# A change to a kernel

A Trainium2 kernel in raw Bass. Each change is traced through the code before it is run; then its result is given, and at the end why.

## The inputs

From the reference program:

~~~python
D_MODEL = 1024
BATCH = 1
SEQ = 256
DEPTH = 2
HEAD_DIM = 64
N_HEADS_A = 8
N_HEADS_B = 8
N_KV_B = 2
GQA_GROUP = N_HEADS_B // N_KV_B
DILATED_BRANCHES = ((128, 1), (512, 4), (2048, 16))
SWA_WINDOW = 128
BLK = 128
ROPE_THETA = 10000.0
D_FF = 3584
N_EXPERTS = 8
TOP_K = 2
RMS_EPS = 1e-5
WIDTH_A = N_HEADS_A * HEAD_DIM
WIDTH_B = N_HEADS_B * HEAD_DIM
KV_WIDTH_B = N_KV_B * HEAD_DIM
MIX_WIDTH = WIDTH_A + WIDTH_B
IN_SIZES = (WIDTH_A, WIDTH_A, WIDTH_A, WIDTH_B, KV_WIDTH_B, KV_WIDTH_B)
IN_WIDTH = sum(IN_SIZES)
IN_SPLITS = tuple(int(c) for c in np.cumsum(IN_SIZES)[:-1])
N_DENSE = (DEPTH + 1) // 2
N_MOE = DEPTH // 2
DEPTH_2 = 1
CTX_LEN = 256
GRID_W = 64
N_HEADS = 8
D_ATTN = N_HEADS * 2 * HEAD_DIM
D_HYENA = D_MODEL
SHORT_CONV = 3
FILTER_EMB = 33
FILTER_ORDER = 64
DECAY_TARGET = 1e-2
FAST_DECAY_PCT = 0.3
SLOW_DECAY_PCT = 1.5
D_FF_2 = 2816
Q_BLOCK = 128
N_MOD = 9
N_PROJ = 3 * D_HYENA + 3 * D_ATTN + 2 * D_MODEL
EPS = 1e-6
_drawn_inputs = setup_inputs
def setup_inputs(seed=0):
    out = dict(first_inputs(seed))
    for name, value in second_inputs(seed + 1).items():
        if name != "x":
            out[name + "_2"] = value
    return out
def setup_inputs(seed=0):
    import zlib
    import numpy as np
    out = dict(_drawn_inputs(seed))
    spreads = {}
    factors = {'mix_norm_a': 3.757,
     'mix_norm_b': 3.913,
     'sinks': 4.783,
     'ffn_norm': 3.191,
     'final_norm': 2.795,
     'b_ada_2': 3.733,
     'norm_g_2': 4.8,
     'hy_conv_b_2': 36.881,
     'filt_b1_2': 4.479,
     'filt_b2_2': 4.377,
     'filt_b3_2': 3.135,
     'filt_freq_2': 8.0,
     'lambda_k1_2': 24.632,
     'subln_g_2': 64.0,
     'lambda_q2_2': 3.835,
     'lambda_k2_2': 6.613}
    for name, (base, spread) in spreads.items():
        noise = np.random.default_rng([zlib.crc32(name.encode()), seed]).standard_normal(out[name].shape)
        drawn = base * np.exp(spread * noise) if base else spread * noise
        out[name] = jnp.asarray(drawn.astype(out[name].dtype))
    for name, factor in factors.items():
        out[name] = (out[name] * factor).astype(out[name].dtype)
    return out
~~~

## The kernel

This version passes the check below. Parts that the changes do not touch are left out, as marked.

~~~python
import math
from contextlib import ExitStack
import numpy as np
import concourse.bass as bass
from concourse import mybir
F32 = mybir.dt.float32
F32R = mybir.dt.float32r
I32 = mybir.dt.int32
U32 = mybir.dt.uint32
ALU = mybir.AluOpType
ACT = mybir.ActivationFunctionType
X = mybir.AxisListType.X
P = 128
SEQ = 256
D = 1024
KC = D // P
TILES = SEQ // P
# ... lines 18 to 23 left out
BW = 512
FB = 256
NB1 = FF // FB
NB2 = FF2 // FB
NADA = 9 * D // BW
# ... lines 29 to 36 left out
def shape_constants():
    L = SEQ
    parts = {}
    parts["ident"] = np.eye(P)
# ... lines 41 to 71 left out
    tt = t[:, None]
# ... lines 73 to 109 left out
def build(nc, t, out, AT1, N1, AT2, N2):
    ctx = ExitStack()
    with ctx:
# ... lines 113 to 118 left out
        hT = sb("hT", [P, KC, SEQ])
        hcT = sb("hcT", [P, KC, SEQ])
        xn = sb("xn", [P, TILES, D])
        ringA = sb("ringA", [P, 2, KC, BW])
        ringB = sb("ringB", [P, 2, FB // P, D])
# ... lines 124 to 128 left out
        modT = sb("modT", [P, 6, KC, 2])
        adaS = sb("adaS", [P, 3, 2, KC])
        cT = sb("cT", [P, KC, 32])
        arow = sb("arow", [P, 2, BW])
        sinkr = sb("sinkr", [P, 2, 8])
        rout = sb("rout", [P, KC, NE])
        sg = sb("sg", [P, 2, FB])
        hh = sb("hh", [P, 2, FB])
# ... lines 137 to 149 left out
        with nc.sbuf_tensor("arena", [P, AR_N], F32) as arena:
            pass
        with nc.sbuf_tensor("xs", [P, 2, KC, SEQ], F32R) as xs:
            pass
        SHARED = 2 * KC * P + TILES * P * 3 + TILES * NE
        sb("below", [P, SHARED])
        xgs = sb("xgs", [P, 2, KC, P], F32R)
        As = sb("As", [P, 2, 2, KC // 2, BW], F32R)
        Bs = sb("Bs", [P, FB // P, 2, D], F32R)
        hds = sb("hds", [P, 2, 2, FB // P, P], F32R)
# ... lines 160 to 173 left out
        S = [ar(11776, 4, 384), ar(16896, 4, 384)]
        PT = ar(13312, 4, 384)
        O = ar(14848, TILES, D)
        xgT = ar(0, KC, P)
# ... lines 178 to 189 left out
        x0T, uT = ar(H0, KC, SEQ), ar(H0 + 2048, KC, SEQ)
# ... lines 191 to 195 left out
        qT2 = ar(6144 + 256, KC, SEQ)
        kT2 = ar(8192 + 256, KC, 2 * SEQ)
# ... lines 198 to 204 left out
        def kv_dst(tt, n, cols):
            return kraw[:, tt, n * BW:n * BW + cols] if n < 2 else V2[:, tt, (n - 2) * BW:(n - 2) * BW + cols]
# ... lines 207 to 209 left out
        ps = ctx.enter_context(nc.psum_tensor("ps", [P, 8, 512], F32))
# ... lines 211 to 216 left out
        ident = k1("ident")
# ... lines 218 to 223 left out
        tile_done = sem("tile_done")
# ... lines 225 to 229 left out
        nrm_std, nrm_xn, nt_tp, nt_act, nt_dve = (sem(n) for n in ("nrm_std", "nrm_xn", "nt_tp", "nt_act", "nt_dve"))
        pj_act, pj_dve = sem("pj_act"), sem("pj_dve")
        silu_done, h_ready, tp_done, hdT_ready, down_done, acc_free = (sem(n) for n in ("silu_done", "h_ready", "tp_done", "hdT_ready", "down_done", "acc_free"))
        A_high, A_split = sem("A_high"), sem("A_split")
        B_high, B_low = sem("B_high"), sem("B_low")
        hd_high = sem("hd_high")
# ... lines 236 to 253 left out
        A_LANDED, TILES_THROUGH, landed, through = [], [], [[0, 0], [0, 0]], 0
# ... lines 255 to 263 left out
        def proj(name, nb, tiles=2, by="both"):
# ... lines 265 to 267 left out
            ja += {"both": nb * tiles // 2, "act": nb * tiles, "dve": 0}[by]
            jd += {"both": nb * tiles // 2, "dve": nb * tiles, "act": 0}[by]
        def ffn(name, nb, times=1):
# ... lines 271 to 302 left out
        call = {n: i for i, n in enumerate(NORMS)}
        XR = {n: i + 1 for i, n in enumerate(["out0", "dense", "out1", "moe", "final", "ff0c", "ff0x", "mixer", "ff1"])}
        SQ = {n: i + 1 for i, n in enumerate(["attn0", "mix0", "ffn0", "attn1", "mix1", "ff0c", "ffn1", "final", "ff0x", "ff0c_out", "mixc",
                                              "ff0x_out", "mixx", "wo_out", "ff1", "ff1_out"])}
        COL_OF = {m: j for j, m in enumerate((0, 1, 3, 4, 6, 7))}
# ... lines 308 to 314 left out
        def pairs(eng, nb, first=0, straight=False):
            lo, hi = first // 2, nb // 2
            if straight:
                for n in range(2 * lo, 2 * hi):
                    yield n, n // 2, n % 2
            elif hi - lo > 1:
                with eng.Fori(lo, hi) as i:
                    for u in range(2):
                        yield i * 2 + u, i, u
            elif hi - lo == 1:
                for u in range(2):
                    yield 2 * lo + u, lo, u
            if nb % 2:
                yield nb - 1, nb // 2, 0
        def blocks(eng, nb, body, head=1):
            m = (nb - 1) // 2
            for i in range(head):
                body(i, 0, False)
                body(i, 1, False)
            with eng.Fori(head, m) as i:
                body(i, 0, False)
                body(i, 1, False)
            for n in range(2 * m, nb):
# ... lines 338 to 343 stand in the diff
            return not isinstance(v, int) or v > 0
        def emptied(p, i, u, tt):
            T = p["tiles"]
            if p["by"] == "both":
                return (pj_act, i * T + (T // 2 * u + tt // 2 + 1 + p["ja"])) if tt % 2 == 0 else (pj_dve, i * T + (T // 2 * u + tt // 2 + 1 + p["jd"]))
            if p["by"] == "act":
                return pj_act, i * (2 * T) + (T * u + tt + 1 + p["ja"])
            return pj_dve, i * (2 * T) + (T * u + tt + 1 + p["jd"])
        class Chain:
            def __init__(self, eng, sm):
                self.eng, self.sm, self.n = eng, sm, 0
            def done(self, ins):
                ins.then_inc(self.sm, 1)
                self.n += 1
                self.eng.wait_ge(self.sm, self.n)
        block = ctx.enter_context(nc.Block())
        @block.sync
        def _(sp):
            w2d = lambda ap: ap.rearrange("(k p) n -> p k n", p=P)
            def half_free(a, h):
                if a - 2 in SPLIT:
                    sp.wait_ge(A_split, 2 * SPLIT[a - 2] + h + 1)
                elif h == 0:
                    sp.wait_ge(A_lo_free, a - 1)
                else:
                    sp.wait_ge(tile_done, TILES_THROUGH[a - 2])
            def load_A(a, n, w, width=BW, first=0):
                v = w2d(w)
                for h in range(2):
# ... lines 373 to 375 left out
                    sp.dma_start(ringA[:, a % 2, sl, 0:width], v[:, sl, bass.ds(n * BW + first, width)]).then_inc(A_full[a % 2][h], 16)
# ... lines 377 to 379 left out
            def load_ffn(p, wg, wu, wd, e=0):
                nb = p["nb"]
                vd = wd.rearrange("(k p) n -> p k n", p=P)
                def A(n, i, u):
                    a0 = p["a"] + u
                    for h in range(2):
                        if isinstance(i, int) and i == 0 and a0 - 2 not in SPLIT:
                            half_free(a0, h)
                        else:
                            sp.wait_ge(A_split, e * (2 * nb) + i * 4 + (2 * (p["q"] + u) - 3 + h))
                        sl = slice(4 * h, 4 * h + 4)
                        sp.dma_start(ringA[:, a0 % 2, sl, 0:FB], w2d(wg)[:, sl, bass.ds(n * FB, FB)]).then_inc(A_full[a0 % 2][h], 16)
                        sp.dma_start(ringA[:, a0 % 2, sl, FB:BW], w2d(wu)[:, sl, bass.ds(n * FB, FB)]).then_inc(A_full[a0 % 2][h], 16)
# ... lines 393 to 417 left out
            def load_experts(p, wg, wu, wd):
                nb = p["nb"]
                def A(e, i, u):
                    n, a0 = i * 2 + u, p["a"] + u
                    g, up = wg(e), wu(e)
                    for h in range(2):
                        if isinstance(e, int) and isinstance(i, int) and i == 0:
                            half_free(a0, h)
                        else:
                            sp.wait_ge(A_split, e * (2 * nb) + i * 4 + (2 * (p["q"] + u) - 3 + h))
                        sl = slice(4 * h, 4 * h + 4)
                        sp.dma_start(ringA[:, a0 % 2, sl, 0:FB], w2d(g)[:, sl, bass.ds(n * FB, FB)]).then_inc(A_full[a0 % 2][h], 16)
                        sp.dma_start(ringA[:, a0 % 2, sl, FB:BW], w2d(up)[:, sl, bass.ds(n * FB, FB)]).then_inc(A_full[a0 % 2][h], 16)
# ... lines 431 to 463 left out
            for l in range(2):
                wi = t["w_in"][l * D:(l + 1) * D, :]
                p = ph[f"in{l}"]
                for n in range(5):
                    load_A(p["a"] + n, n, wi, FB if n == 4 else BW)
# ... lines 469 to 488 left out
            for n, nm in enumerate(("filt_b1_2", "filt_b2_2", "filt_b3_2", "filt_freq_2")):
# ... lines 490 to 494 left out
            sp.wait_ge(i_used, KC)
            for n, nm in enumerate(("lambda_q1_2", "lambda_k1_2", "lambda_q2_2", "lambda_k2_2")):
# ... lines 497 to 510 left out
        def _(pe):
            mm = nc.tensor.matmul
            tr = nc.tensor.transpose
            def norm(c):
                for k in range(KC):
# ... lines 516 to 520 left out
                    for tt in range(TILES):
                        last = tr(ps[:, 2 + k % 2, tt * P:(tt + 1) * P], xn[:, tt, k * P:(k + 1) * P], ident)
# ... lines 523 to 526 left out
            def project(p, lhs, bank=lambda u, tt: 4 + 2 * u + tt, last_cols=BW, between=None):
                nb, T = p["nb"], p["tiles"]
                if p["ja"]:
                    pe.wait_ge(pj_act, p["ja"])
                    pe.wait_ge(pj_dve, p["jd"])
                for n, i, u in pairs(pe, nb, straight=not p["ja"]):
                    a0 = p["a"] + u
                    cols = last_cols if nb % 2 and isinstance(n, int) and n == nb - 1 else BW
                    for tt in range(T):
                        if not (isinstance(n, int) and n < 2):
                            pe.wait_ge(*emptied(p, i - 1, u, tt))
                        for k in range(KC):
                            if tt == 0 and k % 4 == 0:
                                pe.wait_ge(A_full[a0 % 2][k // 4], i * 16 + A_LANDED[a0])
                            m = mm(ps[:, bank(u, tt), 0:cols], lhs(tt, k), ringA[:, a0 % 2, k, 0:cols], start=k == 0, stop=k == KC - 1)
                            if tt == T - 1 and k == 3:
                                m.then_inc(A_lo_free, 1)
                        m.then_inc(tile_done, 1)
                    if between and n == 0:
                        between()
            def feed(p, lhs, T, e=0, ready=None, xsm=None, after=None, head=1, leads=True, drains=True):
# ... lines 548 to 587 stand in the diff
                                for half in range(2):
                                    m = mm(ps[:, 4 + 2 * tt + half, :], hds[:, buf, l, q, :], Bs[:, q, r, half * 512:(half + 1) * 512],
                                           start=first and q == 0 and n == 0, stop=q == 1 and n == 2, skip_group_check=True)
                        m.then_inc(down_done, 2 // T)
                def body(i, u, last):
                    lead = leads and isinstance(i, int) and i == 0 and u == 0
                    prev = (i, 0) if u else (i - 1, 1)
                    gu(i, u, 0)
                    if not lead:
                        turn(*prev)
                    gu(i, u, 1)
                    if not lead:
                        down(*prev)
                    if after and isinstance(i, int):
                        after(2 * i + u)
                    if last and drains:
                        turn(i, u)
                        down(i, u)
                blocks(pe, nb, body, head)
            moe = ph["moe"]
            def gather(e):
                pe.wait_ge(sel_ready, e + 1)
                if not isinstance(e, int) or e >= 2:
                    pe.wait_ge(added, 2 * e - 2)
                for half in range(2):
                    for k in range(4):
                        for tt in range(TILES):
                            o = (4 * half + k) * P
                            last = mm(ps[:, 6 + half, k * P:(k + 1) * P], xn[:, tt, o:o + P], sel[:, tt, :], start=tt == 0, stop=tt == TILES - 1)
                    last.then_inc(gathered, 1)
            def scatter(e, tt):
                if tt == 0:
                    pe.wait_ge(selgT_ready, e + 1)
                    pe.wait_ge(acc_free, e + (moe["f"] + 1))
                    if not isinstance(e, int) or e < NE - 1:
                        pe.wait_ge(xg_ready, 2 * e + 4)
                if tt or isinstance(e, int) and e == NE - 1:
                    pe.wait_ge(added, 2 * e + tt)
                for half in range(2):
                    last = mm(ps[:, 6 + half, :], selgT[:, tt, :], ye[:, half * 512:(half + 1) * 512], start=True, stop=True)
                last.then_inc(mixed_back, 1)
            def expert(e):
                first, final = isinstance(e, int) and e == 0, isinstance(e, int) and e == NE - 1
                def after(n):
                    if n in (2, 3) and not first:
                        scatter(e - 1, n - 2)
                    if n == NB1 - 2:
                        pe.wait_ge(selg_ready, e + 1)
                        for tt in range(TILES):
                            last = tr(ps[:, 3, tt * P:(tt + 1) * P], selg[:, tt, :], ident)
# ... lines 638 to 641 left out
            def spread_row(n):
                m, half = n // 2, n % 2
                pe.wait_ge(row_copied, n + 1)
                if m in COL_OF:
# ... lines 646 to 648 left out
                    for k in range(4):
                        last = mm(ps[:, 1, 2 * k:2 * k + 2], arow[:, n % 2, k * P:(k + 1) * P], both_rows, start=True, stop=True)
                    last.then_inc(spread, 1)
                else:
                    for q, (g, who) in enumerate(GATE_OF[m]):
                        pe.wait_ge(spread_copied, units_before(n) + q)
                        mm(ps[:, 1, :], k1("pick")[:, who * P:(who + 1) * P], arow[:, n % 2, :], start=True, stop=True).then_inc(spread, 1)
            def modulation(l, j):
# ... lines 657 to 662 left out
                for k in range(KC):
# ... lines 664 to 666 left out
                    m = mm(ps[q:q + 32, 1, :], cT[:, k, :], ringA[:, a0 % 2, k, :], start=k < 4, stop=k >= 4)
                    if k == 3:
                        m.then_inc(A_lo_free, 1)
                m.then_inc(tile_done, 1)
            def heads(l):
# ... lines 672 to 676 left out
                def turn_heads(c):
# ... lines 678 to 681 left out
                    for tt in range(TILES):
                        last = tr(ps[:, qk_bank(c), tt * P:(tt + 1) * P], qr[:, tt, c * P:(c + 1) * P], ident)
                    last.then_inc(qt_tp, 1)
                def scores(g):
# ... lines 686 to 688 left out
                    for j in range(4):
                        cq, ck, o, _ = head(4 * g + j)
                        mm(ps[:, 4 + j, 0:P], qkT[o:o + HD, cq, 0:P], qkT[o:o + HD, ck, 0:P], start=True, stop=True)
                        last = mm(ps[:, 4 + j, P:384], qkT[o:o + HD, cq, P:SEQ], qkT[o:o + HD, ck, :], start=True, stop=True)
                    last.then_inc(sc_done, 1)
                def turn_weights(g):
                    gi = 4 * l + g
                    pe.wait_ge(e_ready, gi + 1)
                    for j in range(4):
                        if 4 * gi + j >= 2:
                            pe.wait_ge(pt_act if j % 2 == 0 else pt_dve, 2 * gi + j // 2)
                        for q in range(3):
                            last = tr(ps[:, 2 + j % 2, q * P:(q + 1) * P], S[g % 2][:, j, q * P:(q + 1) * P], ident)
                        last.then_inc(pt_done, 1)
                def values(g):
# ... lines 704 to 706 left out
                    for j in range(4):
                        v = head(4 * g + j)[3]
                        pe.wait_ge(pt_act if j % 2 == 0 else pt_dve, 2 * gi + j // 2 + 1)
                        mm(ps[:, 0, j * P:j * P + HD], PT[:, j, 0:P], qkv[:, 0, v:v + HD], start=True, stop=True)
                        mm(ps[:, 0, j * P + HD:j * P + P], PT[:, j, P:2 * P], qkv[:, 0, v:v + HD], start=True, stop=False)
                        last = mm(ps[:, 0, j * P + HD:j * P + P], PT[:, j, 2 * P:3 * P], qkv[:, 1, v:v + HD], start=False, stop=True)
# ... lines 713 to 744 left out
            split_stream = lambda l, tt, k: xs[:, l, k, tt * P:(tt + 1) * P]
# ... lines 746 to 748 left out
            for g in range(3):
                r = VROWS[g]
                last = tr(ps[:, 2, g * P:g * P + r], vst[0:r, g, :], ident[0:r, 0:r])
            last.then_inc(vt_done, 1)
            for l in range(2):
                norm(call[f"attn{l}"])
                norm_ready(call[f"attn{l}"])
                project(ph[f"in{l}"], stream, last_cols=FB)
# ... lines 757 to 765 left out
                if l == 0:
                    feed(ph["dense"], split_stream, 2, ready=1, xsm=xs_split)
            pe.wait_ge(rows_in, 16 * 3)
            for tt in range(TILES):
                for k in range(KC):
                    last = mm(ps[:, 0, tt * NE:(tt + 1) * NE], stream(tt, k), rout[:, k, :], start=k == 0, stop=k == KC - 1)
# ... lines 772 to 774 left out
            mm(ps[:, 0, c0:c0 + NE], before, chosen[:, 0, :], start=True, stop=True)
            mm(ps[:, 0, c0 + NE:c0 + 2 * NE], before, chosen[:, 1, :], start=True, stop=False)
            mm(ps[:, 0, c0 + NE:c0 + 2 * NE], ones, chosen[:, 0, :], start=False, stop=True)
            for tt in range(TILES):
                last = mm(ps[:, 0, c0 + 2 * NE:c0 + 3 * NE], ones, chosen[:, tt, :], start=tt == 0, stop=tt == TILES - 1)
# ... lines 780 to 793 left out
            feed(ph["ff0c"], split_stream, 2, ready=2 * ph["ff0c"]["xc"] + 1, xsm=xs_split)
            norm(call["ff0x"])
            feed(ph["ff0x"], split_stream, 2, ready=2 * ph["ff0x"]["xc"] + 1, xsm=xs_split)
# ... lines 797 to 802 left out
            for j in range(3):
# ... lines 804 to 807 left out
                mm(ps[0:64, 0, 0:SEQ], flt[0:kk, 64 * j:64 * j + 64], rhs, start=True, stop=True).then_inc(f_mm, 1)
            pe.wait_ge(f_sin, 3)
            for tt in range(TILES):
                if tt:
                    pe.wait_ge(f_h, tt)
                for q in range(4):
                    last = mm(ps[:, 4 + q, :], flt[0:64, 256 + tt * P:256 + (tt + 1) * P],
# ... lines 815 to 817 left out
            for c in range(KC):
                for tt in range(TILES):
                    last = mm(ps[:, 0, c:c + 1], ha[:, tt, c * P:(c + 1) * P], ones[:, 0:1], start=tt == 0, stop=tt == TILES - 1)
# ... lines 821 to 823 left out
            for q in range(10):
# ... lines 825 to 828 left out
                for tt in range(TILES):
                    last = mm(ps[:, 4 + q % 4, :], dft[:, tt, colof[fc]:colof[fc] + P], src[:, tt, half * 512:(half + 1) * 512],
# ... lines 831 to 835 left out
            for n, i, u in pairs(pe, 6, straight=True):
                a0 = p["a"] + u
                for j in range(4):
                    if not (isinstance(n, int) and n == 0):
                        pe.wait_ge(z_used, i * 8 + (4 * u + j - 3))
                    for k in range(KC):
                        if j == 0 and k % 4 == 0:
                            pe.wait_ge(A_full[a0 % 2][k // 4], i * 16 + A_LANDED[a0])
                        m = mm(ps[:, 4 + j, 0:SEQ], ringA[:, a0 % 2, k, j * P:(j + 1) * P], hT[:, k, :], start=k == 0, stop=k == KC - 1)
                        if j == 3 and k == 3:
                            m.then_inc(A_lo_free, 1)
                    m.then_inc(tile_done, 1)
            pe.wait_ge(z_used, 24)
            for tt in range(TILES):
                for half in range(2):
# ... lines 851 to 853 left out
                    for c in range(4):
                        last = tr(ps[:, 2 + q % 2, c * P:(c + 1) * P], uT[:, 4 * half + c, tt * P:(tt + 1) * P], ident)
                    last.then_inc(ut_tp, 1)
            pe.wait_ge(ut_copied, 4)
            for half in range(2):
                if half:
                    pe.wait_ge(y_ready, 1)
                for fc in range(4):
                    for tt in range(TILES):
                        last = mm(ps[:, 4 + fc, :], dft[:, tt, fc * P:(fc + 1) * P], utok[:, tt, half * 512:(half + 1) * 512],
# ... lines 864 to 866 left out
            for c in range(KC):
# ... lines 868 to 871 left out
                for fc in range(4):
                    last = mm(ps[:, c % 2, 0:SEQ], Y[:, fc, c * P:(c + 1) * P], idft[:, fc, :], start=fc == 0, stop=fc == 3)
                last.then_inc(i_mm, 1)
            pe.wait_ge(i_used, KC)
            project(ph["hyo"], lambda tt, k: uT[:, k, tt * P:(tt + 1) * P])
            project(ph["q2"], stream)
            project(ph["kv2"], both, bank=lambda u, tt: 4 * (1 - u) + tt)
            pe.wait_ge(pj_act, ph["gt2"]["ja"])
            pe.wait_ge(pj_dve, ph["gt2"]["jd"])
            for c in range(KC):
                for who in range(3):
# ... lines 883 to 886 left out
                    for tt in range(TILES):
                        src = qraw[:, tt, c * P:(c + 1) * P] if who == 0 else kraw[:, 2 * (who - 1) + tt, c * P:(c + 1) * P]
                        last = tr(ps[:, 2 + q % 2, tt * P:(tt + 1) * P], src, ident)
# ... lines 890 to 892 left out
            def scores(n):
# ... lines 894 to 896 left out
                for m in range(2):
                    last = mm(ps[:, 4 + 2 * (n % 2) + m, :], qT2[HD * m:HD * m + HD, h, tt * P:(tt + 1) * P], kT2[HD * m:HD * m + HD, h, :], start=True, stop=True)
                last.then_inc(s2_mm, 1)
            def gates_part(n):
                p, tile, half = ph["gt2"], n // 2, n % 2
                a0, tt, bank = p["a"] + tile // 2, tile % 2, 1 + 2 * (tile % 2)
                if half == 0 and tile >= 2:
                    pe.wait_ge(pj_act, p["ja"] + tile - 1)
                for k in range(4 * half, 4 * half + 4):
                    if tt == 0 and k % 4 == 0:
                        pe.wait_ge(A_full[a0 % 2][half], A_LANDED[a0])
                    m = mm(ps[:, bank, :], stream(tt, k), ringA[:, a0 % 2, k, :], start=k == 0, stop=k == KC - 1)
                if half:
                    m.then_inc(tile_done, 1)
# ... lines 911 to 914 left out
            for n in range(NU):
# ... lines 916 to 921 left out
                for q in range(4):
                    last = tr(ps[:, 2, q * P:(q + 1) * P], E2[:, n % 2, 0, q * P:(q + 1) * P], ident)
# ... lines 924 to 928 left out
                for q in range(4):
                    last = mm(ps[:, 0, 0:P], PT2[:, n % 2, q * P:(q + 1) * P], V2[:, q, h * P:(h + 1) * P], start=q == 0, stop=q == 3)
                last.then_inc(s2_pv, 1)
            for c in range(KC):
# ... lines 933 to 936 left out
                for tt in range(TILES):
                    last = tr(ps[:, 2 + q % 2, tt * P:(tt + 1) * P], O2[:, tt, c * P:(c + 1) * P], ident)
# ... lines 939 to 942 left out
            for c in range(KC):
# ... lines 944 to 947 left out
                for tt in range(TILES):
                    last = tr(ps[:, 2 + q % 2, tt * P:(tt + 1) * P], YH[:, tt, c * P:(c + 1) * P], ident)
# ... lines 950 to 954 left out
            feed(ph["ff1"], split_stream, 2, ready=2 * ph["ff1"]["xc"] + 1, xsm=xs_split)
        @block.gpsimd
        def _(pool):
# ... lines 958 to 961 left out
            for m, j in COL_OF.items():
                last = G.tensor_tensor(modT[:, j, :, :], modT[:, j, :, :], vcol[:, 2, 8 * m:8 * m + 8].unsqueeze(2).broadcast_to([P, KC, 2]), ALU.add)
# ... lines 964 to 970 left out
            for w, (gain, bias, rows_, fac) in enumerate(((1, 2, (0, 1), 0.5), (3, 5, (2,), 1.0), (5, 8, (3,), 0.5))):
# ... lines 972 to 983 left out
        def _(act):
# ... lines 985 to 1005 left out
            def chunks(c, scale, bias, dst, parts=False):
                for k in range(0, KC, 2):
                    act.wait_ge(nt_tp, 8 * c + k + 1)
                    kw = {} if bias is None else dict(bias=bias(k))
                    A(dst[:, k, :], ps[:, 2 + k % 2, 0:SEQ], ACT.Copy if bias is None else ACT.Identity, scale=scale(k), **kw).then_inc(nt_act, 1)
                    if parts and k % 4 == 2:
                        h = k // 4
                        act.wait_ge(nt_act, 4 * c + 2 * (h + 1))
                        act.wait_ge(nt_dve, 4 * c + 2 * (h + 1))
                        A(xs[:, 0, 4 * h:4 * h + 4, :], dst[:, 4 * h:4 * h + 4, :], ACT.Copy).then_inc(xs_high, 1)
            def copy_out(p, dst, func=ACT.Copy, last_cols=BW, bank=lambda u, tt: 4 + 2 * u + tt, straight=True):
                nb, T = p["nb"], p["tiles"]
                for n, i, u in pairs(act, nb, straight=straight):
                    cols = last_cols if nb % 2 and isinstance(n, int) and n == nb - 1 else BW
                    for tt in range(0, T, 2 if p["by"] == "both" else 1):
                        act.wait_ge(tile_done, i * (2 * T) + (u * T + tt + 1 + p["td"]))
                        A(dst(tt, n, cols), ps[:, bank(u, tt), 0:cols], func).then_inc(pj_act, 1)
            def A_parts(p, e, i, u, h):
                act.wait_ge(A_full[(p["a"] + u) % 2][h], e * (16 * p["nb"]) + i * 32 + A_LANDED[p["a"] + u])
                if h == 0:
                    act.wait_ge(A_lo_free, e * p["nb"] + i * 2 + (p["a"] + u))
                else:
                    act.wait_ge(tile_done, e * (2 * p["nb"]) + i * 4 + TILES_THROUGH[p["a"] + u - 1])
                A(As[:, h, 0, :, :], ringA[:, (p["a"] + u) % 2, 4 * h:4 * h + 4, :], ACT.Copy).then_inc(A_high, 1)
            def x_parts(src, c, high=xs_high):
                act.wait_ge(nt_act, 4 * (c + 1))
                act.wait_ge(nt_dve, 4 * (c + 1))
                for h in range(2):
                    A(xs[:, 0, 4 * h:4 * h + 4, :], src[:, 4 * h:4 * h + 4, :], ACT.Copy).then_inc(high, 1)
# ... lines 1035 to 1046 stand in the diff
                    if not (leads and isinstance(i, int) and i == 0 and u == 0):
                        hidden(*((i, 0) if u else (i - 1, 1)))
                    nxt = (i + 1, 0) if u else (i, 1)
                    if not last or ahead:
                        A_parts(p, e, *nxt, 0)
                    if last and split_rows:
                        split_rows(0)
                    for tt in range(T):
                        act.wait_ge(tile_done, thru(p, T, e, i, u, tt))
# ... lines 1056 to 1062 stand in the diff
                        split_rows(1)
                    b0 = p["b"] + u
                    act.wait_ge(B_full[b0 % 2], e * (8 * nb) + i * 16 + 16 * (b0 // 2 + 1))
                    v = ffn_count(p, 2, e, i, u, 1, 1)
                    if started(v):
                        act.wait_ge(down_done, v)
                    A(Bs[:, :, 0, :], ringB[:, b0 % 2, :, :], ACT.Copy).then_inc(B_high, 1)
                    if last and drains:
                        hidden(i, u)
                blocks(act, nb, body, head)
            def spread_row(n):
                m, half = n // 2, n % 2
                for q in range(UNITS[n]):
                    act.wait_ge(spread, units_before(n) + q + 1)
                    if m in COL_OF:
                        A(modT[:, COL_OF[m], 4 * half:4 * half + 4, :], ps[:, 1, 0:8].rearrange("p (k w) -> p k w", w=2), ACT.Copy).then_inc(spread_copied, 1)
                    else:
                        A(gateG[:, GATE_OF[m][q][0], half * BW:(half + 1) * BW], ps[:, 1, :], ACT.Copy).then_inc(spread_copied, 1)
            def modulation(l, j):
                n = NADA // 2 * l + j
                act.wait_ge(tile_done, ph[f"ada{l}"]["td"] + j + 1)
                if n >= 2:
                    act.wait_ge(spread, units_before(n - 1))
                A(arow[:, n % 2, :], ps[:, 1, :], ACT.Copy).then_inc(row_copied, 1)
            def rows_part(e, h):
                act.wait_ge(xg_ready, 2 * e + (h + 1))
                A(xgs[:, 0, 4 * h:4 * h + 4, :], xgT[:, 4 * h:4 * h + 4, :], ACT.Copy).then_inc(xg_high, 1)
            def keep_y(e):
                act.wait_ge(down_done, e * (2 * NB1) + (ph["moe"]["s"] + 2 * NB1))
                A(ye[:, :], ps[:, 4:6, :].rearrange("p a b -> p (a b)"), ACT.Copy).then_inc(acc_free, 1)
            def expert(e):
                first, final = isinstance(e, int) and e == 0, isinstance(e, int) and e == NE - 1
                def before(n):
                    if n == 1 and not first:
                        keep_y(e - 1)
                    if n == NB1 - 1:
                        act.wait_ge(selg_tp, e + 1)
                        A(selgT[:, :, :].rearrange("p a b -> p (a b)"), ps[:, 3, 0:TILES * P], ACT.Copy).then_inc(selgT_ready, 1)
# ... lines 1101 to 1105 left out
            A(cT[:, :, 0:2].rearrange("p k w -> p w k"), vcol[:, 0, 96:112].rearrange("p (w k) -> p w k", w=2), ACT.Silu).then_inc(c_silu, 1)
# ... lines 1107 to 1115 left out
            for l in range(2):
                norm(call[f"attn{l}"], [(x_in, 32)] if l == 0 else [(x_ready, XR["dense"])], lambda tt: x[:, tt, :], col(8 * l), dst=hT)
                copy_out(ph[f"in{l}"], lambda tt, n, cols: qkv[:, tt, n * BW:n * BW + cols], last_cols=FB)
                def heads_out(c):
                    act.wait_ge(qt_tp, 14 * l + c + 1)
                    A(qkT[:, c, :], ps[:, qk_bank(c), 0:SEQ], ACT.Copy).then_inc(qt_act, 1)
# ... lines 1122 to 1145 left out
                for g in range(4):
                    spread_row(row + 2 * g + 1)
                    for j in (0, 2):
                        act.wait_ge(pt_done, 4 * (4 * l + g) + j + 1)
                        A(PT[:, j, :], ps[:, 2, 0:384], ACT.Copy).then_inc(pt_act, 1)
# ... lines 1151 to 1172 left out
            nc.scalar.preload_act_table(ACT.Silu)
# ... lines 1174 to 1189 left out
            def acc_squares(nm, c):
                act.wait_ge(nt_tp, 8 * (call[c] + 1))
                act.wait_ge(down_done, ph[nm]["s"] + 2 * NB2)
# ... lines 1193 to 1208 left out
            for q in range(0, 10, 2):
# ... lines 1210 to 1212 left out
                A(KF[:, q // 2, 0:512], ps[:, 4 + q % 4, :], ACT.Copy).then_inc(k_copied, 1)
            for q in range(4):
                act.wait_ge(ut_tp, q + 1)
                A(utok[:, q // 2, (q % 2) * 512:(q % 2 + 1) * 512], ps[:, 2 + q % 2, :], ACT.Copy).then_inc(ut_copied, 1)
            act.wait_ge(i_used, KC)
            copy_out(ph["hyo"], lambda tt, n, cols: YH[:, tt, n * BW:(n + 1) * BW])
            copy_out(ph["q2"], lambda tt, n, cols: qraw[:, tt, n * BW:(n + 1) * BW])
            copy_out(ph["kv2"], kv_dst, bank=lambda u, tt: 4 * (1 - u) + tt)
            for q in range(0, 24, 2):
                act.wait_ge(qt_tp, 28 + q + 1)
                A(qk_dst(q), ps[:, 2, 0:SEQ], ACT.Copy).then_inc(qt_act, 1)
# ... lines 1224 to 1234 left out
            for n in range(16):
# ... lines 1236 to 1238 left out
                A(PT2[:, n % 2, :], ps[:, 2, :], ACT.Copy).then_inc(s2_pt, 1)
                if n < 15:
                    weigh(n + 1)
                if n % 2:
                    tile, p = n // 2, ph["gt2"]
                    act.wait_ge(tile_done, p["td"] + tile + 1)
                    b, tt = tile // 2, tile % 2
                    A((SGh if b < 2 else SGd)[:, tt, (b % 2) * BW:(b % 2 + 1) * BW], ps[:, 1 + 2 * tt, :], ACT.Copy).then_inc(pj_act, 1)
            act.wait_ge(sl_sq, 1)
            A(small[:, 432:448], small[:, 416:432], ACT.Sqrt, scale=1.0 / P, bias=epsc[1e-6]).then_inc(sl_std, 1)
            for q in range(24, 32, 2):
                act.wait_ge(qt_tp, 28 + q + 1)
                A(hcT[:, q - 24, :], ps[:, 2, 0:SEQ], ACT.Copy).then_inc(qt_act, 1)
# ... lines 1252 to 1255 left out
            for q in range(32, 40, 2):
                act.wait_ge(qt_tp, 28 + q + 1)
                A(hcT[:, q - 32, :], ps[:, 2, 0:SEQ], ACT.Copy).then_inc(qt_act, 1)
            copy_out(ph["wo"], lambda tt, n, cols: YH[:, tt, n * BW:(n + 1) * BW])
# ... lines 1260 to 1268 left out
        def _(dve):
# ... lines 1270 to 1286 left out
            def chunks(c, scale, dst, bias=None, parts=None):
                for k in range(1, KC, 2):
# ... lines 1289 to 1295 left out
            def x_low(src, done, h, high, split):
                dve.wait_ge(high, 2 * done + h + 1)
                V.tensor_tensor(xs[:, 1, 4 * h:4 * h + 4, :], src[:, 4 * h:4 * h + 4, :], f32(xs[:, 0, 4 * h:4 * h + 4, :]), ALU.subtract).then_inc(split, 1)
            def copy_out(p, dst, last_cols=BW, bank=lambda u, tt: 4 + 2 * u + tt):
                nb, T = p["nb"], p["tiles"]
                for n, i, u in pairs(dve, nb, straight=True):
                    cols = last_cols if nb % 2 and n == nb - 1 else BW
                    for tt in range(1, T, 2):
                        dve.wait_ge(tile_done, n * T + tt + 1 + p["td"])
                        V.tensor_copy(dst(tt, n, cols), ps[:, bank(u, tt), 0:cols]).then_inc(pj_dve, 1)
            def add_out(p, between):
                for n in range(p["nb"]):
                    for tt in range(TILES):
                        dve.wait_ge(tile_done, 2 * n + tt + 1 + p["td"])
                        x_ = x[:, tt, n * BW:(n + 1) * BW]
                        V.tensor_tensor(x_, x_, ps[:, 4 + 2 * (n % 2) + tt, :], ALU.add).then_inc(pj_dve, 1)
                    if n == 0 and between:
                        dve.wait_ge(mods_ready, 1)
                        between()
                dve.wait_ge(pj_dve, p["jd"] + 2 * p["nb"])
                dve.sem_inc(x_ready, 1)
            def reduce_angle(src, dst, k):
                ch.done(V.tensor_scalar(k, src, 1.0 / (2 * math.pi), MAGIC, ALU.mult, ALU.add))
                ch.done(V.tensor_scalar(k, k, MAGIC, None, ALU.subtract))
                ch.done(V.scalar_tensor_tensor(dst, k, -C1, src, ALU.mult, ALU.add))
                ch.done(V.scalar_tensor_tensor(dst, k, -C2, dst, ALU.mult, ALU.add))
                ch.done(V.scalar_tensor_tensor(dst, k, -C3, dst, ALU.mult, ALU.add))
                ch.done(V.tensor_scalar(dst, dst, PI_IN, -PI_IN, ALU.min, ALU.max))
            def A_parts(p, e, i, u, h):
                dve.wait_ge(A_high, e * (2 * p["nb"]) + i * 4 + (2 * (p["q"] + u) + h + 1))
                V.tensor_tensor(As[:, h, 1, :, :], ringA[:, (p["a"] + u) % 2, 4 * h:4 * h + 4, :], f32(As[:, h, 0, :, :]), ALU.subtract).then_inc(A_split, 1)
            def x_parts(src, done, high=xs_high, split=xs_split):
                for h in range(2):
                    x_low(src, done, h, high, split)
# ... lines 1330 to 1340 stand in the diff
                    nxt = (i + 1, 0) if u else (i, 1)
                    if not last or ahead:
                        A_parts(p, e, *nxt, 0)
                    if last and split_rows:
                        split_rows(0)
# ... lines 1346 to 1355 stand in the diff
                        split_rows(1)
                    dve.wait_ge(B_high, e * nb + i * 2 + (p["b"] + u + 1))
                    V.tensor_tensor(Bs[:, :, 1, :], ringB[:, (p["b"] + u) % 2, :, :], f32(Bs[:, :, 0, :]), ALU.subtract).then_inc(B_low, 1)
                    if after and isinstance(i, int):
                        after(2 * i + u)
                    if last and drains:
                        hidden(i, u)
                blocks(dve, nb, body, head)
                if drains:
                    dve.wait_ge(down_done, e * (2 * nb) + (p["s"] + 2 * nb))
            def acc(tt):
                return ps[:, 4 + 2 * tt:6 + 2 * tt, :].rearrange("p a b -> p (a b)")
            def one_hot(e, n, gated):
                flat = lambda v: v[:, bass.ds(e, 1), :].rearrange("p o t -> p (o t)")
                pcol, gcol = (small[:, 346:348], small[:, 348:350]) if gated else (small[:, 350:352], small[:, 352:354])
                V.tensor_copy(pcol, flat(slots))
                V.tensor_copy(gcol, flat(gates)).then_inc(col_ready, 1)
                dve.wait_ge(col_ready, n)
                for tt in range(TILES):
                    if gated:
                        last = V.tensor_scalar(selg[:, tt, :], k1("iota"), pcol[:, tt:tt + 1], gcol[:, tt:tt + 1], ALU.is_equal, ALU.mult)
# ... lines 1377 to 1388 left out
            def rows_part(e, h):
                dve.wait_ge(xg_high, 2 * e + (h + 1))
                V.tensor_tensor(xgs[:, 1, 4 * h:4 * h + 4, :], xgT[:, 4 * h:4 * h + 4, :], f32(xgs[:, 0, 4 * h:4 * h + 4, :]), ALU.subtract).then_inc(xg_split, 1)
            def expert(e):
                first, final = isinstance(e, int) and e == 0, isinstance(e, int) and e == NE - 1
# ... lines 1394 to 1453 left out
            for l in range(2):
# ... lines 1455 to 1459 left out
                for n in range(5):
                    cols = FB if n == 4 else BW
                    dve.wait_ge(tile_done, p["td"] + 2 * n + 2)
                    V.tensor_copy(qkv[:, 1, n * BW:n * BW + cols], ps[:, 5 + 2 * (n % 2), 0:cols]).then_inc(pj_dve, 1)
# ... lines 1464 to 1481 left out
                def maxima(g):
# ... lines 1483 to 1489 left out
                    if g >= 2:
                        sk = sinkr[:, l, 4 * (g - 2):4 * (g - 2) + 4].unsqueeze(2).broadcast_to([P, 4, 2])
                        ch.done(V.tensor_tensor(nm2(168 + o), nm2(168 + o), sk, ALU.max))
                        ch.done(V.tensor_tensor(nm2(136 + o), sk, nm2(168 + o), ALU.subtract))
# ... lines 1494 to 1551 left out
            V.tensor_tensor(small[:, 304:306], top[:, :, 1], top[:, :, 0], ALU.subtract).then_inc(rt_exp, 1)
# ... lines 1553 to 1567 left out
            ch.done(V.tensor_scalar(slots[:, :, :], slots[:, :, :], 1.0, None, ALU.subtract))
# ... lines 1569 to 1627 left out
            for tt in range(TILES):
# ... lines 1629 to 1636 left out
                ch.done(V.tensor_tensor(hd[:, tt, :], hs[:, tt, :], hd[:, tt, :], ALU.subtract))
# ... lines 1638 to 1640 left out
            ch.done(V.tensor_scalar(rn, ps[:, 0, 0:KC], 1e-6, None, ALU.add))
# ... lines 1642 to 1646 left out
            for c in range(24):
                bk = ps[:, 4 + c % 4, :]
                dst = x0T[:, c, :] if c < 8 else uT[:, c - 8, :] if c < 16 else xn[:, 0, 0:SEQ]
                dve.wait_ge(tile_done, ph["z"]["td"] + c + 1)
# ... lines 1651 to 1658 left out
            for half in range(2):
# ... lines 1660 to 1662 left out
                for fc in range(2):
# ... lines 1664 to 1668 left out
                    V.tensor_tensor(Y[:, fc, cs_], Y[:, fc, cs_], t1, ALU.subtract)
# ... lines 1670 to 1674 left out
            for c in range(KC):
# ... lines 1676 to 1681 left out
            copy_out(ph["hyo"], lambda tt, n, cols: YH[:, tt, n * BW:(n + 1) * BW])
            copy_out(ph["q2"], lambda tt, n, cols: qraw[:, tt, n * BW:(n + 1) * BW])
# ... lines 1684 to 1689 left out
            copy_out(ph["kv2"], kv_dst, bank=lambda u, tt: 4 * (1 - u) + tt)
# ... lines 1691 to 1704 left out
            ch.done(V.tensor_tensor(lam, small[:, 388:389], small[:, 389:390], ALU.subtract))
# ... lines 1706 to 1716 left out
            for n in range(16):
# ... lines 1718 to 1724 left out
                V.scalar_tensor_tensor(e0, e0, ri[:, 0:1], e1, ALU.mult, ALU.subtract).then_inc(s2_p, 1)
# ... lines 1726 to 1744 left out
            for n in range(2):
                for tt in range(TILES):
                    c = slice(n * BW, (n + 1) * BW)
                    dve.wait_ge(tile_done, p["td"] + 2 * n + tt + 1)
# ... lines 1749 to 1754 left out
            copy_out(ph["wo"], lambda tt, n, cols: YH[:, tt, n * BW:(n + 1) * BW])
# ... lines 1756 to 1783 left out
~~~

## The check

Each version is built for the chip and then run in the instruction-level simulator with its race detector on. The run must end, and the outputs must be finite and agree with the reference within bounds. A version can fail by a data race, a semaphore race, a deadlock, NaN or inf, wrong values, a read of memory that it has not written, or a refusal by the build. The simulator fills memory that was never written with NaN and refuses most reads of bytes that still belong to an earlier tile.

## Change 1, to the kernel above

~~~diff
--- before.py
+++ after.py
@@ -338,6 +338,8 @@
                 body(m, n % 2, n == nb - 1)
         def ffn_count(p, T, e, i, u, tt, back=0):
             return e * (2 * p["nb"]) + i * 4 + (2 * u + (tt + 1) * (2 // T) - 2 * back + p["s"])
+        def turned(p, e, i, u, back=0):
+            return e * p["nb"] + i * 2 + (u + 1 - back)
         def thru(p, T, e, i, u, tt, back=0):
             return ffn_count(p, T, e, i, u, tt, back) + (p["td"] - p["s"])
         def started(v):
@@ -548,40 +550,50 @@
                 nb = p["nb"]
                 def gu(i, u, h):
                     a_ = e * (2 * nb) + i * 4 + (2 * (p["q"] + u) + h + 1)
-                    for tt in range(T):
-                        bank = tt if T == 2 else u
-                        if h == 0:
-                            v = ffn_count(p, T, e, i, u, tt, 3 - T)
-                            if started(v):
-                                pe.wait_ge(h_ready, v)
-                        if tt == 0:
-                            pe.wait_ge(A_split, a_)
-                            if isinstance(i, int) and i == 0 and u == 0:
-                                pe.wait_ge(xsm, ready + h)
+                    if h == 0:
+                        v = ffn_count(p, T, e, i, u, T - 1, 3 - T)
+                        if started(v):
+                            pe.wait_ge(h_ready, v)
+                    pe.wait_ge(A_split, a_)
+                    if isinstance(i, int) and i == 0 and u == 0:
+                        pe.wait_ge(xsm, ready + h)
+                    if T == 2:
+                        for q in range(2):
+                            if q == 1 and h == 0 and isinstance(i, int) and i == 0 and u == 0:
+                                pe.wait_ge(xsm, ready + 1)
+                            for o in (q, 2 + q):
+                                for k in range(4 * h, 4 * h + 4):
+                                    for n, (l, r) in enumerate(((0, 0), (1, 0), (0, 1))):
+                                        m = mm(ps[:, 2 * (o % 2) + o // 2, 0:SEQ], As[:, h, r, k % 4, o * P:(o + 1) * P], xs[:, l, k, :],
+                                               start=k == 0 and n == 0, stop=k == KC - 1 and n == 2)
+                            if h == 1:
+                                m.then_inc(tile_done, 1)
+                    else:
                         for k in range(4 * h, 4 * h + 4):
                             for n, (l, r) in enumerate(((0, 0), (0, 1), (1, 0))):
-                                m = mm(ps[:, bank, :], lhs(l, tt, k), As[:, h, r, k % 4, :], start=k == 0 and n == 0, stop=k == KC - 1 and n == 2)
+                                m = mm(ps[:, u, :], lhs(l, 0, k), As[:, h, r, k % 4, :], start=k == 0 and n == 0, stop=k == KC - 1 and n == 2)
                         if h == 1:
-                            m.then_inc(tile_done, 2 // T)
+                            m.then_inc(tile_done, 2)
                     if h == 0:
                         m.then_inc(A_lo_free, 1)
                 def turn(i, u):
-                    for tt in range(T):
-                        pe.wait_ge(h_ready, ffn_count(p, T, e, i, u, tt))
-                        v = ffn_count(p, T, e, i, u, tt, 1)
-                        if started(v):
-                            pe.wait_ge(hdT_ready, v)
-                        for q in range(2):
-                            m = tr(ps[:, 2 + tt, q * P:(q + 1) * P], hh[:, tt if T == 2 else u, q * P:(q + 1) * P], ident)
-                        m.then_inc(tp_done, 2 // T)
+                    if T == 2:
+                        return
+                    pe.wait_ge(h_ready, ffn_count(p, T, e, i, u, 0))
+                    v = ffn_count(p, T, e, i, u, 0, 1)
+                    if started(v):
+                        pe.wait_ge(hdT_ready, v)
+                    for q in range(2):
+                        m = tr(ps[:, 2, q * P:(q + 1) * P], hh[:, u, q * P:(q + 1) * P], ident)
+                    m.then_inc(tp_done, 1)
                 def down(i, u):
                     first = isinstance(i, int) and i == 0 and u == 0
                     for tt in range(T):
                         buf = tt if T == 2 else u
                         if first and tt == 0 and (p["f"] or not isinstance(e, int)):
                             pe.wait_ge(acc_free, e + p["f"])
-                        pe.wait_ge(hdT_ready, ffn_count(p, T, e, i, u, tt))
                         if tt == 0:
+                            pe.wait_ge(hdT_ready, ffn_count(p, T, e, i, u, T - 1))
                             pe.wait_ge(B_low, e * nb + i * 2 + (p["b"] + u + 1))
                         for q in range(2):
                             for n, (l, r) in enumerate(((0, 0), (0, 1), (1, 0))):
@@ -1035,12 +1047,16 @@
             def feed(p, T, e=0, ahead=False, head=1, leads=True, drains=True, before=None, split_rows=None):
                 nb = p["nb"]
                 def hidden(i, u):
-                    for tt in range(T):
-                        act.wait_ge(tp_done, ffn_count(p, T, e, i, u, tt))
-                        v = ffn_count(p, T, e, i, u, tt, 1)
-                        if started(v):
-                            act.wait_ge(down_done, v)
-                        A(hds[:, tt if T == 2 else u, 0, :, :].rearrange("p a b -> p (a b)"), ps[:, 2 + tt, 0:FB], ACT.Copy).then_inc(hd_high, 2 // T)
+                    v = ffn_count(p, T, e, i, u, T - 1, 1)
+                    if started(v):
+                        act.wait_ge(down_done, v)
+                    if T == 1:
+                        act.wait_ge(tp_done, turned(p, e, i, u))
+                        A(hds[:, u, 0, :, :].rearrange("p a b -> p (a b)"), ps[:, 2, 0:FB], ACT.Copy).then_inc(hd_high, 2)
+                    else:
+                        for q in range(2):
+                            act.wait_ge(h_ready, ffn_count(p, T, e, i, u, q))
+                            A(hds[:, :, 0, q, :], hh[:, q, :].rearrange("p (t s) -> p t s", t=TILES), ACT.Copy).then_inc(hd_high, 1)
                 def body(i, u, last):
                     if before and isinstance(i, int):
                         before(2 * i + u)
@@ -1056,7 +1072,7 @@
                         v = ffn_count(p, T, e, i, u, tt, 3 - T)
                         if started(v):
                             act.wait_ge(h_ready, v)
-                        A(sg[:, tt if T == 2 else u, :], ps[:, tt if T == 2 else u, 0:FB], ACT.Silu).then_inc(silu_done, 2 // T)
+                        A(sg[:, tt if T == 2 else u, :], ps[:, 2 * tt if T == 2 else u, 0:FB], ACT.Silu).then_inc(silu_done, 2 // T)
                     if not last or ahead:
                         A_parts(p, e, *nxt, 1)
                     if last and split_rows:
@@ -1330,11 +1346,13 @@
             def feed(p, T, e=0, ahead=False, head=1, leads=True, drains=True, after=None, split_rows=None):
                 nb = p["nb"]
                 def hidden(i, u):
-                    for tt in range(T):
-                        buf = tt if T == 2 else u
-                        dve.wait_ge(hd_high, ffn_count(p, T, e, i, u, tt))
-                        flat = lambda v: v.rearrange("p a b -> p (a b)")
-                        V.tensor_tensor(flat(hds[:, buf, 1, :, :]), ps[:, 2 + tt, 0:FB], f32(flat(hds[:, buf, 0, :, :])), ALU.subtract).then_inc(hdT_ready, 2 // T)
+                    for q in range(T):
+                        dve.wait_ge(hd_high, ffn_count(p, T, e, i, u, q))
+                        if T == 1:
+                            flat = lambda v: v.rearrange("p a b -> p (a b)")
+                            V.tensor_tensor(flat(hds[:, u, 1, :, :]), ps[:, 2, 0:FB], f32(flat(hds[:, u, 0, :, :])), ALU.subtract).then_inc(hdT_ready, 2)
+                        else:
+                            V.tensor_tensor(hds[:, :, 1, q, :], hh[:, q, :].rearrange("p (t s) -> p t s", t=TILES), f32(hds[:, :, 0, q, :]), ALU.subtract).then_inc(hdT_ready, 1)
                 def body(i, u, last):
                     if not (leads and isinstance(i, int) and i == 0 and u == 0):
                         hidden(*((i, 0) if u else (i - 1, 1)))
@@ -1346,10 +1364,16 @@
                     for tt in range(T):
                         buf = tt if T == 2 else u
                         dve.wait_ge(silu_done, ffn_count(p, T, e, i, u, tt))
-                        v = ffn_count(p, T, e, i, u, tt, 3 - T)
-                        if started(v):
-                            dve.wait_ge(tp_done, v)
-                        V.tensor_tensor(hh[:, buf, :], sg[:, buf, :], ps[:, buf, FB:BW], ALU.mult).then_inc(h_ready, 2 // T)
+                        if T == 1:
+                            v = turned(p, e, i, u, 2)
+                            if started(v):
+                                dve.wait_ge(tp_done, v)
+                            V.tensor_tensor(hh[:, u, :], sg[:, u, :], ps[:, u, FB:BW], ALU.mult).then_inc(h_ready, 2)
+                        else:
+                            v = ffn_count(p, T, e, i, u, tt, 1)
+                            if started(v):
+                                dve.wait_ge(hdT_ready, v)
+                            V.tensor_tensor(hh[:, tt, :], sg[:, tt, :], ps[:, 2 * tt + 1, 0:SEQ], ALU.mult).then_inc(h_ready, 1)
                     if not last or ahead:
                         A_parts(p, e, *nxt, 1)
                     if last and split_rows:
~~~

### Trace

1. The diff, hunk by hunk.
- New helper `turned`: a tp_done count without `p["s"]`.
- PE `gu`: for T == 2, weights become the stationary operand and `xs[:, l, k, :]` the moving one; banks 0-3, tile_done, A_lo_free, h_ready, xsm. T == 1 keeps bank u.
- PE `turn`: empty for T == 2; tp_done goes up by 1 for T == 1.
- PE `down`: hdT_ready is waited once, for the whole block.
- ACT `hidden`: for T == 2 it copies hh into `hds[:, :, 0, q, :]`, waiting h_ready and down_done.
- ACT Silu: bank `2 * tt`.
- DVE `hidden`: for T == 2 the low part comes from hh.
- DVE product: up half from bank `2 * tt + 1`, with an hdT_ready wait in place of tp_done.

2. Layout. As has 512 columns: load_ffn puts gate in 0:FB and up in FB:BW, with FB = 256. Tiles o = 0,1 are gate and 2,3 are up. Bank `2 * (o % 2) + o // 2` gives o=0→0, o=2→1, o=1→2, o=3→3. So q=0 fills banks 0 and 1, and q=1 fills 2 and 3. Output is 128 ff rows by 256 tokens. ACT reads gate at bank 2*tt and DVE reads up at 2*tt+1, with tt acting as q. `hh[:, q, :]` then holds ff rows of q by 256 tokens, and `(t s)` with t=2 cuts it into two 128-token halves for `hds[:, t, 0, q, :]`, shape [P,2,128] on both sides. `down` uses `hds[:, buf, l, q, :]` (ff rows by tokens of tt) against `Bs[:, q, r, ...]`: the same contraction as before. FB equals SEQ, so hh and sg fit exactly.

3. Operands. As is [128,128] stationary and xs [128,256] moving, both F32R; output is 256 fp32 in one bank. `split_stream` for all printed T=2 calls (dense, ff0c, ff0x, ff1) is xs, so replacing `lhs` by xs is the same data. The pairs (0,0),(1,0),(0,1) as (l,r) are the same three products. The DVE product has one PSUM input; the new subtract has two SBUF inputs starting on the same partition.

4. Accumulation groups. Each bank has one group, opened at k=0,n=0 in h=0 and closed at k=7,n=2 in h=1. Between halves PE runs only `down(prev)` later, in banks 4-7. The Trainium skill's PSUM page says first_mm clears bits across its bank and the written quadrants; four separate banks cannot disturb each other.

5. Are banks 2 and 3 free when the first block writes them? They hold the norm transposes `ps[:, 2 + k % 2, ...]`, read by ACT and DVE chunks. Formerly the first write there came much later. Now q=1, h=0 at (0,0) has `pe.wait_ge(xsm, ready + 1)`. The second xs_split follows the second xs_high, which ACT issues after nt_act and nt_dve reach 4(c+1), in x_parts, or 4c+4 in chunks at k=6. So all eight chunk reads are done. Banks 0 and 1 start under the same `ready` wait the old code had.

6. Could that extra wait deadlock? A_lo_free for the first tile now needs xs half 1. The first consumer of that increment is A_parts for (0,1), inside the first body on ACT. Half 1 depends on nt_act/nt_dve, not on this A_lo_free. The ACT chunk code puts the copy in the norm, ahead of feed; DVE's placement is in left-out lines.

7. Block-to-block reuse. `ffn_count(p, T, e, i, u, T - 1, 1)` at dense (0,1), s=0: 2+2-2 = 2, both products of block 0. At i=3,u=0: 12+2-2 = 12, six blocks done. Each product waits silu_done, so h_ready covers both the ACT gate read and the DVE up read of banks 0-3 before any overwrite. Within a block, ACT reads bank 0 at tile_done +1 while PE finishes banks 2 and 3: different banks. tile_done's q=0 increment sits on o=2's last matmul; the tensor engine page says MATMULs complete in program order, so bank 0 is done too.

8. Semaphore totals. tile_done is 1+1 per block for T=2, and 2 at once for T=1, as TILES_THROUGH expects. A_lo_free increments once, on q=1,o=3, so all h=0 reads of As and hence its rewrite are covered. hd_high, hdT_ready, h_ready are still 2 per block. tp_done now counts only moe. moe e=0: turn gives 1 at (0,0); ACT waits turned = 1. At e=1, (0,0), nb=14: 15. DVE back=2 at (1,0): 2+1-2 = 1, the earlier use of hh[:, 0]. At (0,0),(0,1): -1 and 0, no wait. Dense no longer increments tp_done, so dropping s is right. No printed line uses tp_done elsewhere.

9. hh reuse in T=2. Product tt waits hdT_ready at prev block's tt: (0,1), tt=0: 2+1-2 = 1. That subtract read hh[:, 0] and had waited hd_high 1, so ACT's read is over too. DVE's own earlier `hidden(prev)` supplies the count, so it does not stall. Dense→moe: DVE's drained hidden waited all hd_high. moe→ff0c: s-1 is met only by the even total s, after the last PE transpose read hh.

10. hds reuse. ACT waits down_done to the previous block's second tile before writing both t halves, so no matmul still reads them. DVE's low write follows hd_high. `down` waits hdT_ready for both q before tt=0, which it now needs, and tt=1 inherits it in PE order.

11. Cycle test for block b. PE gu(b,0) needs h_ready(b-1). DVE h(b-1) needs hidden(b-2), A_parts(b,0) and silu(b-1). hidden(b-2) on ACT needs down(b-3), issued by PE in body b-2, and h_ready(b-2), already passed. A_parts(b,0) needs gu(b-1,0); silu needs gu(b-1,1), whose A_split came in DVE body b-2. Everything points backward. Last block (dense 13): ACT Bs waits down(12), which PE issues after gu(13,1); then hidden(13) needs h_ready; then down(13). It ends.

12. After feed, PE's next norm writes banks 2,3: the final down waited hdT_ready, which follows every read of these banks.

13. Forecast: the riskiest new access is the q=1 matmul into banks 2 and 3 at the first block of each T=2 feed, closed by `pe.wait_ge(xsm, ready + 1)`. The remaining doubt is in left-out lines, such as an unseen tp_done user. A pass is expected.

Verdict before the run: it passes the check (chance of passing: 87 in 100).

### Result

The version passed the check. It also gave the right result on a Trainium2 chip.

## Why change 1 passed

A near version failed with a data race:

~~~text
PsumBankConflict: PSUM bank conflict (core 0): PE WRITE(ps) and the earlier Activation READ(ps) both use PSUM bank 2, partitions 0-31, and nothing orders them: the earlier instruction is Activation instruction #108 and engine PE is only synchronized with Activation instructions through #107.
Prior Instruction I-9470 : ACT Activation wait:S[nt_tp]>=23 out=[dt.float32@hT_set+1536:[[2048, 128], [1, 256]]] in=[dt.float32@ps_set+1024:[[4096, 128], [1, 256]], 0, dt.float32@vcol_set+22:[[384, 128], [1, 1]], 0] func=ActivationFunctionType.Copy  update:S[nt_act]++1
[cut]
~~~

From that version to this one:

~~~diff
--- before.py
+++ after.py
@@ -560,8 +560,10 @@
                     if T == 2:
                         for q in range(2):
+                            if q == 1 and h == 0 and isinstance(i, int) and i == 0 and u == 0:
+                                pe.wait_ge(xsm, ready + 1)
                             for o in (q, 2 + q):
                                 for k in range(4 * h, 4 * h + 4):
                                     for n, (l, r) in enumerate(((0, 0), (1, 0), (0, 1))):
-                                        m = mm(ps[:, o, 0:SEQ], As[:, h, r, k % 4, o * P:(o + 1) * P], xs[:, l, k, :],
+                                        m = mm(ps[:, 2 * (o % 2) + o // 2, 0:SEQ], As[:, h, r, k % 4, o * P:(o + 1) * P], xs[:, l, k, :],
                                                start=k == 0 and n == 0, stop=k == KC - 1 and n == 2)
                             if h == 1:
@@ -1071,5 +1073,5 @@
                         if started(v):
                             act.wait_ge(h_ready, v)
-                        A(sg[:, tt if T == 2 else u, :], ps[:, tt if T == 2 else u, 0:FB], ACT.Silu).then_inc(silu_done, 2 // T)
+                        A(sg[:, tt if T == 2 else u, :], ps[:, 2 * tt if T == 2 else u, 0:FB], ACT.Silu).then_inc(silu_done, 2 // T)
                     if not last or ahead:
                         A_parts(p, e, *nxt, 1)
@@ -1372,5 +1374,5 @@
                             if started(v):
                                 dve.wait_ge(hdT_ready, v)
-                            V.tensor_tensor(hh[:, tt, :], sg[:, tt, :], ps[:, 2 + tt, 0:SEQ], ALU.mult).then_inc(h_ready, 1)
+                            V.tensor_tensor(hh[:, tt, :], sg[:, tt, :], ps[:, 2 * tt + 1, 0:SEQ], ALU.mult).then_inc(h_ready, 1)
                     if not last or ahead:
                         A_parts(p, e, *nxt, 1)
~~~

The weak place is the first block of each two-tile feed, where the gate and up products now also fill banks 2 and 3. Those banks held the norm's transposes `ps[:, 2 + k % 2, ...]`, and the last chunks may still be being read. The added `pe.wait_ge(xsm, ready + 1)` before `q == 1` keeps it right. That count follows the second `xs_high`, and the printed ACT lines issue that only after `nt_act` and `nt_dve` show all eight chunk reads done. Bank `2 * (o % 2) + o // 2` leaves `q == 0` with banks 0 and 1.

The near version had neither: bank `o` sent `q == 0` to banks 0 and 2 under only the first half's wait. Its message names the ACT read with `nt_tp` >= 23, which is 8·2 + 6 + 1, so chunk 6 of norm call 2; the output offset 1536 = 6·256 agrees. PE was ordered only through #107, one instruction short of that read. The new mapping and wait remove that case, with the Silu and product banks moved to match.

The rule comes from the message and the Trainium skill's PSUM page: two engines on one bank and quadrant must be ordered. The chip result was right in the run given.

The trace in hindsight. Step 5 decided it: it found that the norm's transposes still occupy banks 2 and 3 and closed that with `pe.wait_ge(xsm, ready + 1)`, the very line the near version lacks. No step's conclusion is false, but step 4 misplaces `down(*prev)`: it runs after `gu(i, u, 1)`, and between the halves there is only `turn`, which is empty for `T == 2`. Recounted: 23 fits its chunk reads, the waits 2 and 12 in step 7, and 15 and 1 in step 8. Steps 5 and 6 rested partly on left-out lines: DVE's chunk code, where the `xs_split` increments of a norm with `parts` are made, is not printed. The pass settles step 6's deadlock doubt and step 13's unseen `tp_done` user, for the simulator; the chip gave the right result too.

To carry over. When a change makes a matmul write PSUM banks that an earlier phase used for transposes, check that the first such write waits for a count that covers the last read of each of those banks, not just the first half of the data.
